# A change to a kernel

A Trainium2 kernel in raw Bass. Each change is traced through the code before it is run; then its result is given, and at the end why.

## The inputs

From the reference program:

~~~python
D_MODEL = 1024
BATCH = 1
SEQ = 512
DEPTH = 2
RMS_EPS = 1e-6
L2_EPS = 1e-6
CHUNK = 64
CONV_K = 4
GDN_HEADS = 4
GDN_DK = 128
GDN_DV = 128
HGRN_HEADS = 4
HGRN_DK = 128
HGRN_DV = 128
RET_HEADS = 4
RET_DK = D_MODEL // RET_HEADS
RET_DV = 2 * RET_DK
ROPE_BASE = 10000.0
N_GROUPS = 4
EXPERTS_PER_GROUP = 4
N_EXPERTS = N_GROUPS * EXPERTS_PER_GROUP
D_EXPERT = 256
TOP_K_INNER = 2
N_EVEN = (DEPTH + 1) // 2
N_ODD = DEPTH // 2
GDN_QK_W = GDN_HEADS * GDN_DK
GDN_V_W = GDN_HEADS * GDN_DV
GDN_CONV_W = 2 * GDN_QK_W + GDN_V_W
HGRN_K_W = HGRN_HEADS * HGRN_DK
HGRN_V_W = HGRN_HEADS * HGRN_DV
EVEN_SPLITS = (GDN_CONV_W, GDN_V_W, GDN_HEADS, GDN_HEADS, HGRN_K_W, HGRN_K_W, HGRN_V_W, HGRN_V_W)
EVEN_IN = sum(EVEN_SPLITS)
EVEN_MIX_W = GDN_V_W + HGRN_V_W
RET_QK_W = RET_HEADS * RET_DK
RET_V_W = RET_HEADS * RET_DV
ODD_SPLITS = (RET_QK_W, RET_QK_W, RET_V_W, RET_V_W)
ODD_IN = sum(ODD_SPLITS)
ODD_MIX_W = RET_V_W
kernel_name = 'hybrid_gdn_hgrn2_retnet_hmoe'
def setup_inputs(seed: int = 0) -> dict:
    key = jax.random.key(seed)
    ks = jax.random.split(key, 24)
    f32 = jnp.float32
    def normal(k, shape, scale):
        return scale * jax.random.normal(k, shape, f32)
    def gain(k, shape):
        return 1.0 + 0.02 * jax.random.normal(k, shape, f32)
    dt = jnp.exp(jax.random.uniform(ks[6], (N_EVEN, GDN_HEADS), f32, math.log(1e-3), math.log(1e-1)))
    return {
        'x': normal(ks[0], (BATCH, SEQ, D_MODEL), 1.0),
        'norm_mix_w': gain(ks[1], (DEPTH, D_MODEL)),
        'norm_ffn_w': gain(ks[2], (DEPTH, D_MODEL)),
        'even_w_in': normal(ks[3], (N_EVEN, D_MODEL, EVEN_IN), D_MODEL ** -0.5),
        'gdn_conv_w': normal(ks[4], (N_EVEN, CONV_K, GDN_CONV_W), CONV_K ** -0.5),
        'gdn_a_log': jnp.log(jax.random.uniform(ks[5], (N_EVEN, GDN_HEADS), f32, 1.0, 16.0)),
        'gdn_dt_bias': dt + jnp.log(-jnp.expm1(-dt)),
        'gdn_norm_w': gain(ks[7], (N_EVEN, GDN_DV)),
        'hgrn_lb_logits': normal(ks[8], (DEPTH + 1, HGRN_K_W), 0.1),
        'hgrn_norm_w': gain(ks[9], (N_EVEN, HGRN_DV)),
        'even_w_out': normal(ks[10], (N_EVEN, EVEN_MIX_W, D_MODEL), EVEN_MIX_W ** -0.5),
        'odd_w_in': normal(ks[11], (N_ODD, D_MODEL, ODD_IN), D_MODEL ** -0.5),
        'ret_norm_w': gain(ks[12], (N_ODD, RET_DV)),
        'odd_w_out': normal(ks[13], (N_ODD, ODD_MIX_W, D_MODEL), ODD_MIX_W ** -0.5),
        'router_c_w': normal(ks[14], (DEPTH, D_MODEL, N_GROUPS), D_MODEL ** -0.5),
        'router_c_b': normal(ks[15], (DEPTH, N_GROUPS), 0.01),
        'router_f_w': normal(ks[16], (DEPTH, D_MODEL, N_EXPERTS), D_MODEL ** -0.5),
        'router_f_b': normal(ks[17], (DEPTH, N_EXPERTS), 0.01),
        'moe_w_gate_up': normal(ks[18], (DEPTH, N_EXPERTS, D_MODEL, 2 * D_EXPERT), D_MODEL ** -0.5),
        'moe_w_down': normal(ks[19], (DEPTH, N_EXPERTS, D_EXPERT, D_MODEL), D_EXPERT ** -0.5),
        'final_norm_w': gain(ks[20], (D_MODEL,)),
    }
def setup_inputs(seed=0):
    import zlib
    import numpy as np
    out = dict(_drawn_inputs(seed))
    spreads = {}
    factors = {'hgrn_lb_logits': 8.0,
     'ret_norm_w': 4.38,
     'router_c_b': 4.778,
     'router_f_b': 4.415,
     'final_norm_w': 2.957}
    for name, (base, spread) in spreads.items():
        noise = np.random.default_rng([zlib.crc32(name.encode()), seed]).standard_normal(out[name].shape)
        drawn = base * np.exp(spread * noise) if base else spread * noise
        out[name] = jnp.asarray(drawn.astype(out[name].dtype))
    for name, factor in factors.items():
        out[name] = (out[name] * factor).astype(out[name].dtype)
    return out
~~~

## The kernel

This version passes the check below. Parts that the changes do not touch are left out, as marked.

~~~python
from contextlib import ExitStack
import concourse.bass as bass
from concourse import mybir
import numpy as np
F32 = mybir.dt.float32
F32R = mybir.dt.float32r
I32 = mybir.dt.int32
I8 = mybir.dt.int8
BF16 = mybir.dt.bfloat16
U32 = mybir.dt.uint32
ALU = mybir.AluOpType
ACT = mybir.ActivationFunctionType
AX = mybir.AxisListType
P = 128
SEQ = 512
DM = 1024
# ... lines 17 to 24 left out
NE = 16
NG = 4
EPG = 4
FE = 256
# ... lines 29 to 33 left out
SLOT_TILES = NE + 7
EMPTY = 4096.0
LEVELS = (1, 2, 4, 8, 16, 32)
DVE_LO = range(26, 36)
EVEN_COL = {"q": 0, "k": 512, "v": 1024, "z": 1536, "hq": 2056, "hf": 2568, "hi": 3080, "hg": 3592}
BLOCKS = [("even_in", n, EVEN_COL[n]) for n in ("q", "k", "v", "hf", "hi", "hq", "z", "hg")]
# ... lines 40 to 47 left out
MOE_PIECE = (4 * 10, 4 * 26 + 6 * NE)
NPIECE = 4 * len(BLOCKS) + 12 * NE
def first_piece(db):
    return 4 * db + (6 * NE if db >= MOE_AT[0] else 0)
# ... lines 52 to 54 left out
def splits_at(step):
# ... lines 56 to 58 left out
    if k == "part" and step[1] == 7:
        if step[3][0] == 0:
            return [first_piece(7) + 3] if step[2] == 0 else []
        return [first_piece(8) + step[2]]
    if k == "piece" or k == "part" and step[3][0] == 0:
        return [first_piece(step[1]) + step[2] + 3]
    return []
def dve_splits_at(step):
    k = step[0]
    if k == "part" and step[1] == 7:
        at = splits_at(step) if step[3][0] > 0 else {0: [first_piece(7) + 2], 1: [first_piece(7) + 3]}.get(step[2], [])
    elif k == "piece" or k == "part" and step[3][0] == 0:
        at = [first_piece(step[1]) + step[2] + 2]
    else:
        at = []
    return [i for i in at if i in DVE_LO]
def raw_slot(i):
    for m in MOE_PIECE:
# ... lines 77 to 88 left out
def rot_index(db):
    return [b for b, (_, w, _) in enumerate(BLOCKS) if isinstance(w, tuple) and w[0] in ("rq", "rk")].index(db)
def rotary(i):
    if any(m <= i < m + 6 * NE for m in MOE_PIECE):
        return False
    which = BLOCKS[i // 4 if i < MOE_PIECE[0] else (i - 6 * NE) // 4][1]
    return isinstance(which, tuple) and which[0] in ("rq", "rk")
def evac_engine(db):
    kind, which, _ = BLOCKS[db]
    return "dve" if kind.endswith("out") or isinstance(which, tuple) and which[0] != "rg" else "act"
def evac_count(db, t):
    return 4 * sum(evac_engine(b) == evac_engine(db) for b in range(db)) + t + 1
# ... lines 101 to 107 stand in the diff
    return {0: (0,), 1: (1, 2), 3: (3, 4), 5: (5, 6)}.get(c, ())
def schedule():
# ... lines 110 to 115 left out
    def part(db, kp, *ts):
        return ("part", db, kp, ts)
# ... lines 118 to 238 left out
def build(nc, a, out):
    ctx = ExitStack()
    with ctx:
        def sb(name, shape, dt=F32):
            return ctx.enter_context(nc.sbuf_tensor(name, shape, dt))
        def sem(name):
# ... lines 245 to 251 stand in the diff
        X = sb("x", [P, NT, DM])
        with nc.sbuf_tensor("overflow_x", [P, DM], F32) as over_xt:
            pass
        HTH = sb("hT_hi", [P, KD, SEQ], F32R)
        with nc.sbuf_tensor("overflow_y", [P, DM], F32) as over_yt:
            pass
        HTL = sb("hT_lo", [P, KD, SEQ], F32R)
# ... lines 259 to 268 left out
        S = sb("state", [P, 512])
# ... lines 270 to 275 left out
        idx = sb("slot_rows", [P, 2, SLOT_TILES], I32)
        cur = sb("cur_rows", [P, 4], U32)
        eid = sb("overflow_expert", [1, 8], I32)
        ps = ctx.enter_context(nc.psum_tensor("ps", [P, 8, 512], F32))
        def reg(off, n):
            return ar[:, off:off + n]
        def rounded(off, n):
            return ar_r[:, off:off + n]
        def v3(ap, k):
            return ap.rearrange("p (k n) -> p k n", k=k)
# ... lines 286 to 345 left out
        def rq_half(hh, c, low):
            return v3(rounded(0, 8192), 4)[:, 2 * c + low, DM + 512 * hh:DM + 512 * hh + 512]
# ... lines 348 to 351 left out
        def rat_half(J, low):
            return rounded(16384 + 1280 * low + (0, 512, 896, 1152)[J], SEQ - P * J)
# ... lines 354 to 374 left out
        def fin(T):
            return reg(DM * T, DM)
        zeros = reg(14336, 256).bitcast(BF16)
        hTf = v3(reg(0, 4096), 8)
        xg = v3(reg(7168, 2048), 2)
        ysb = v3(reg(9216, 2048), 2)
# ... lines 381 to 388 stand in the diff
        def squares(n):
            return reg(11264 if n else 7168, DM)
# ... lines 391 to 393 left out
        def s_(name):
            if name not in SEM:
                SEM[name] = sem(name)
            return SEM[name]
# ... lines 398 to 416 left out
        def in_turn(n, it):
            return n + 12 * (it if isinstance(it, int) else 2)
        def raw_loaded_at(n, it):
            if isinstance(it, int):
                return 16 * raw_load(in_turn(n, it))
            return it * 16 + 16 * (raw_load(in_turn(n, it)) - 2)
        def piece_src(i):
            for l in range(2):
                if MOE_PIECE[l] <= i < MOE_PIECE[l] + 6 * NE:
                    q = i - MOE_PIECE[l]
# ... lines 427 to 433 left out
            kind, which, c = BLOCKS[db]
# ... lines 435 to 448 left out
        def wait_lo(eng, i):
            eng.wait_ge(lo_dve if lo_by_dve(i) else lo_pool, lo_count(i))
# ... lines 451 to 518 left out
        RO = 12288
# ... lines 520 to 538 left out
        slots_u, slotA, slotB = (reg(RO + n, 8).bitcast(U32) for n in (1190, 1198, 2554))
# ... lines 540 to 558 left out
        w_early, w_slot, token_at = small[:, 420:428], small[:, 428:430], v3(small[:, 430:438], 2)
# ... lines 560 to 564 left out
        def overflow_sp(sp, l):
            n = overflow_flag(sp, l)
            with sp.If(n > 0):
                with sp.Fori(0, 7) as j:
                    sp.wait_ge(s_(f"ov_stored{l}"), j + 1)
# ... lines 570 to 573 left out
                    sp.dma_start(ovWg.rearrange("p k c -> p (k c)"), wg).then_inc(s_(f"ov_w{l}"), 16)
                    sp.dma_start(ovWd, wd).then_inc(s_(f"ov_w{l}"), 16)
# ... lines 576 to 580 left out
        def _(sp):
            def load_x(T):
                sp.dma_start(X[:, T, :], a["x"][0].rearrange("(T p) d -> T p d", p=P)[T]).then_inc(s_(f"x_loaded{T}"), 16)
            def load(i):
                before = raw_before(i)
                if before is not None:
                    wait_lo(sp, before)
                for l, m in enumerate(MOE_PIECE):
                    if i == m + NRAW:
                        sp.wait_ge(dense_ready, 4 * (MOE_AT[l] - 1))
                    if i == m + NRAW_MOE:
                        for q in range(2):
                            sp.wait_ge(s_(f"xg_loaded{q}"), 128 * l + 16)
                sp.dma_start(raw_at(i), piece_src(i)).then_inc(raw_loaded[RAW_SLOTS[i]], 16)
            load_x(0)
            sp.dma_start(ident[:, :], a["c_ident"]).then_inc(s_("ident_loaded"), 16)
# ... lines 597 to 607 left out
            with nc.allow_non_contiguous_dma(reason="one value of a head's norm weight per partition"):
                for dst, src in small_ones:
                    sp.dma_start(dst, src).then_inc(s_("consts_loaded"), 16)
            def moe_loads(l):
                m = MOE_PIECE[l]
                for i in range(m, m + 28):
                    load(i)
                with sp.Fori(2, NE // 2 - 1) as it:
                    for j in range(12):
                        n = m + 4 + j
                        sp.wait_ge(lo_dve, it * 12 + (lo_count(n) - 12))
                        sp.dma_start(raw_at(in_turn(n, it)), moe_src(l, it * 2, j // 6, j % 6))\
                            .then_inc(raw_loaded[RAW_SLOTS[in_turn(n, it)]], 16)
                for i in range(m + 88, m + 6 * NE):
                    load(i)
# ... lines 623 to 630 stand in the diff
                for T in range(1, NT):
                    sp.dma_start(YP[T], src[T]).then_inc(s_(f"yp_loaded{T}"), 16)
            for i in range(3, MOE_PIECE[0]):
                load(i)
            moe_loads(0)
            after = MOE_PIECE[0] + 6 * NE
# ... lines 637 to 639 left out
            overflow_sp(sp, 0)
            for i in range(after + 4, MOE_PIECE[1]):
                load(i)
            moe_loads(1)
            for i in range(MOE_PIECE[1] + 6 * NE, NPIECE):
                load(i)
            load_early_rows(1)
            overflow_sp(sp, 1)
            rows_out = out[0].rearrange("(T p) d -> T p d", p=P)
            for T in range(3):
                sp.wait_ge(s_("fin_dve"), T + 1)
                sp.dma_start(rows_out[T], fin(T)).then_inc(s_("out_stored"), 16)
            for hf in range(2):
                c = slice(512 * hf, 512 * hf + 512)
                sp.wait_ge(s_("fin_dve"), 4 + hf)
                sp.dma_start(rows_out[3][:, c], fin(3)[:, c]).then_inc(s_("out_stored"), 16)
            sp.wait_ge(s_("out_stored"), 16 * (NT + 1))
        @block.gpsimd
        def _(pool):
            L = Line(pool, "pool")
            def lo(i):
                if i >= NPIECE or lo_by_dve(i):
                    return
                pool.wait_ge(hi_done, i + 1)
                wait_spl_free(pool, i)
                pool.tensor_tensor(columns_of(i, wl[:, i % NSPL, :, :]), raw_columns(i), columns_of(i, wh[:, i % NSPL, :, :]).bitcast(F32),
                                   ALU.subtract).then_inc(lo_pool, 1)
# ... lines 667 to 679 left out
            def moe(l):
                m = MOE_PIECE[l]
                last_row = pool.to_reg(SEQ - 1)
                last_pair_row = pool.to_reg(2 * SEQ - 1)
# ... lines 684 to 687 left out
                def gather(par):
                    pool.indirect_dma_start(out=xg[:, par, :], out_offset=None, in_=hs_dram[l],
                                            in_offset=bass.IndirectOffsetOnAxis(ap=idx[:, 0, par:par + 1].bitcast(U32), axis=0),
                                            bounds_check=last_row, oob_is_err=False).then_inc(s_(f"xg_loaded{par}"), 16)
# ... lines 692 to 694 left out
                def gather_ahead(it, par):
                    pool.wait_ge(s_("xT_ready"), it * 4 + (32 * l + 2 * par + 2))
                    col = it * 2 + (2 + par)
                    col = slice(col, col + 1) if isinstance(col, int) else bass.ds(col, 1)
                    pool.tensor_copy(cur[:, par:par + 1], idx[:, 0, col].bitcast(U32)).then_inc(G, 1)
                def gather_now(it, par):
                    pool.indirect_dma_start(out=xg[:, par, :], out_offset=None, in_=hs_dram[l],
                                            in_offset=bass.IndirectOffsetOnAxis(ap=cur[:, par:par + 1], axis=0),
                                            bounds_check=last_row, oob_is_err=False).then_inc(s_(f"xg_loaded{par}"), 16)
                def scatter(it, par, g):
                    col = it * 2 + par
                    col = slice(col, col + 1) if isinstance(col, int) else bass.ds(col, 1)
                    pool.tensor_copy(cur[:, 2 + par:3 + par], idx[:, 1, col].bitcast(U32)).then_inc(G, 1)
# ... lines 708 to 710 left out
                    pool.indirect_dma_start(out=y2_dram[l], out_offset=bass.IndirectOffsetOnAxis(ap=cur[:, 2 + par:3 + par], axis=0),
                                            in_=ysb[:, par, :], in_offset=None,
                                            bounds_check=last_pair_row, oob_is_err=False).then_inc(s_(f"y_stored{par}"), 16)
# ... lines 714 to 720 left out
                def two_experts(it):
                    for par in range(2):
                        gather_ahead(it + 1, par)
                        pool.wait_ge(G, it * 4 + (28 * l + 2 * par + 3))
                        carry()
                        gather_now(it, par)
                        scatter(it, par, it * 4 + (28 * l + 2 * par + 4))
                        if par == 1 or not isinstance(it, int):
                            free_last(it, par)
                def late_experts():
                    pool.wait_ge(s_("w_stored"), 16 * (l + 1))
                    for e in range(2):
                        rows = idx[:, 1, LAST + e:LAST + e + 1].bitcast(U32)
# ... lines 734 to 747 stand in the diff
                    free_last(NE // 2 - 2, par)
                free_last(NE // 2 - 1, 0)
                n = overflow_flag(pool, l)
                with pool.If(n > 0):
# ... lines 752 to 759 left out
                    with pool.Fori(0, 7) as j:
                        pool.tensor_copy(cur[:, 0:1], idx[:, 0, bass.ds(j + NE, 1)].bitcast(U32)).then_inc(s_(f"ov_cur{l}"), 1)
# ... lines 762 to 764 left out
                        pool.indirect_dma_start(out=over_x, out_offset=None, in_=hs_dram[l],
                                                in_offset=bass.IndirectOffsetOnAxis(ap=cur[:, 0:1], axis=0),
# ... lines 767 to 773 stand in the diff
                                                bounds_check=last_pair_row, oob_is_err=False).then_inc(s_(f"ov_ydma{l}"), 16)
                        pool.wait_ge(s_(f"ov_ydma{l}"), j * 16 + 16)
                        pool.nop().then_inc(s_(f"ov_stored{l}"), 1)
                for i in range(4):
                    lo(m + 6 * NE + i)
# ... lines 779 to 787 left out
            for step in SCHEDULE:
                if step[0] in ("piece", "part", "rows"):
                    for i in splits_at(step):
                        lo(i)
# ... lines 792 to 795 left out
                elif step[0] == "outnorm":
                    lo(first_piece(step[2]) + 5)
# ... lines 798 to 810 left out
                elif step[0] == "evac" and BLOCKS[step[1]][1] and isinstance(BLOCKS[step[1]][1], tuple) and BLOCKS[step[1]][1][0] == "rg":
# ... lines 812 to 817 left out
        def _(act):
            A = Line(act, "act")
            dense_reads = [0]
            def hi(i):
# ... lines 822 to 825 left out
                act.activation(columns_of(i, wh[:, i % NSPL, :, :]), raw_columns(i), ACT.Copy).then_inc(hi_done, 1)
# ... lines 827 to 902 left out
            def load_wb(n):
# ... lines 904 to 906 left out
                act.dma_start(wb(n), NORM_W[n].rearrange("(a n) -> a n", a=1).broadcast_to([P, DM])).then_inc(s_("wb_loaded"), 16)
# ... lines 908 to 982 left out
            def evac(db, ts_=tuple(range(4))):
                kind, which, _c = BLOCKS[db]
# ... lines 985 to 1055 left out
            def moe(l):
                m = MOE_PIECE[l]
# ... lines 1058 to 1061 left out
                A(act.activation(small[:, 414:415], onec, ACT.Silu))
                used = s_("moe_used")
                def silu(E, par, count):
                    act.wait_ge(used, count)
                    act.activation(sg[:, par, :], ps[:, par, 0:FE], ACT.Silu).then_inc(s_("silu_done"), 1)
# ... lines 1067 to 1073 left out
                def expert(it, par):
                    E = it * 2 + (16 * l + par)
                    b = m + 4 + 6 * par
                    last = isinstance(it, int) and it == NE // 2 - 1
                    def hi_in(j):
# ... lines 1079 to 1081 left out
                        act.activation(wh[:, n % NSPL, :, :], raw_at(in_turn(n, it)), ACT.Copy).then_inc(hi_done, 1)
                    act.wait_ge(s_("aT_ready"), E + 1)
                    act.activation(HTH[:, 4 + par, 0:256], ps[:, 6, 0:256], ACT.Copy).then_inc(s_("aT_hi"), 1)
                    n0 = 0
                    if not last or par == 0:
# ... lines 1087 to 1090 left out
                        if not last:
                            xT_hi(l, it * 2 + (par + 2), par)
                        hi_in(7)
                    if last and par == 1:
                        hi(m + 6 * NE)
# ... lines 1096 to 1102 stand in the diff
                        if last:
                            act.activation(late_hi[:, par, c], ps[:, 2 + hf, :], ACT.Copy, scale=w_slot[:, par:par + 1]).then_inc(s_("y_read"), 1)
                            continue
                        act.activation(ysb[:, par, c], ps[:, 2 + hf, :], ACT.Copy).then_inc(s_("y_read"), 1)
                        if hf == 0:
                            hi_in(8)
# ... lines 1109 to 1115 stand in the diff
                    for par in range(2):
                        expert(it, par)
# ... lines 1118 to 1121 left out
                n = overflow_flag(act, l)
                with act.If(n > 0):
# ... lines 1124 to 1137 stand in the diff
                        act.dma_start(YP[T], src[T]).then_inc(s_(f"ov_w{l}"), 16)
            def xT_hi(l, e, par):
                for g in range(2):
                    act.wait_ge(s_("xT_ready"), e * 2 + (32 * l + g + 1))
                    act.activation(HTH[:, 2 * par + g, :], ps[:, 4 + g, :], ACT.Copy).then_inc(s_("xT_hi"), 1)
            act.dma_start(wb(0), NORM_W[0].rearrange("(a n) -> a n", a=1).broadcast_to([P, DM])).then_inc(s_("wb0_loaded"), 16)
# ... lines 1144 to 1146 left out
            for step in SCHEDULE:
# ... lines 1148 to 1160 left out
                elif k in ("piece", "part", "rows"):
# ... lines 1162 to 1199 left out
                elif k == "evac":
                    if step[1] in (8, 24):
# ... lines 1202 to 1204 left out
                        for dst, src in ((Lst, a["c_Lst"]), (iotas, a["c_iota"]),
# ... lines 1206 to 1208 left out
                                         (rw[:, :, 4:20], a["router_f_w"][l].rearrange("(k p) c -> p k c", p=P)),
                                         (nw, a["norm_ffn_w"][l].rearrange("(k p) -> p k", p=P)),
# ... lines 1211 to 1218 stand in the diff
                    h = step[1]
                    if h > 0:
# ... lines 1221 to 1224 left out
                elif k == "moe":
                    hi(MOE_PIECE[step[1]] + 3)
                    moe(step[1])
        @block.vector
        def _(dve):
            D = Line(dve, "dve")
# ... lines 1231 to 1236 stand in the diff
                lb3 = vec[:, 48:60]
                D(tt(lbs[:, 0:4], lb3[:, 0:4], lb3[:, 4:8], ALU.max))
# ... lines 1239 to 1245 left out
                D(ts(c1, lbs[:, 8:12], -0.5, 0.5, ALU.mult, ALU.add))
# ... lines 1247 to 1249 left out
            def combine(l, T, j):
                dve.wait_ge(s_("yp_second0" if T == 0 and j == 1 else f"yp_loaded{T}"), 16 * (l + 1))
# ... lines 1252 to 1258 stand in the diff
            def add_late(l, T):
                dve.wait_ge(s_("late_rows"), 4 * l + T + 1)
                b = late_banks(l, T)
                D(tt(v3(X[:, T, :], 2), v3(X[:, T, :], 2), ps[:, b:b + 2, :], ALU.add), s_(f"moe_added{l}"))
            def norm(n):
# ... lines 1264 to 1281 stand in the diff
                            combine(0, T + 1, 1)
                            add_late(0, T + 1)
                        lo_tiles(("hT", n, T), T)
                    return
                if n == 4:
                    def last(T):
# ... lines 1288 to 1290 left out
                    for T in (2, 3):
                        for j in range(2):
                            combine(1, T, j)
                        add_late(1, T)
                        last(T - 2)
                    last(2)
# ... lines 1297 to 1322 left out
            def outnorm(l, db):
                c0 = BLOCKS[db][2]
                def add(T):
                    dve.wait_ge(dense_ready, 4 * db + T + 1)
# ... lines 1327 to 1333 stand in the diff
                D(dve.memset(ones_b, 1.0))
# ... lines 1335 to 1351 left out
                D.read(dve.tensor_copy(hTf[:, 4:8, cols(NT - 1)], v3(tile(name), 4)), name)
                slots(l, 0)
            def lo_tiles(name, T):
                for g in range(2):
                    nm = name + (g,)
                    dve.wait_ge(s_("hT_hi_made"), hT_hi_count(nm))
                    hi, lo = (x[:, 4 * g:4 * g + 4, cols(T)] for x in ((HTH2, HTL2) if name[0:3] == ("yT", 1, 0) else (HTH, HTL)))
                    if name[0:2] == ("hT", 2):
                        for j in range(4):
                            k = 4 * g + j
                            ins = stt(lo[:, j, :], tile(nm)[:, cols(j)], nw1[:, k:k + 1], hi[:, j, :].bitcast(F32), ALU.mult, ALU.subtract)
# ... lines 1363 to 1366 left out
                    elif name[0:2] == ("yT", 0):
                        D.read(stt(lo, v3(tile(nm), 4), head_w[:, g:g + 1], hi.bitcast(F32), ALU.mult, ALU.subtract), nm)
                    else:
                        D.read(tt(lo, v3(tile(nm), 4), hi.bitcast(F32), ALU.subtract), nm)
# ... lines 1371 to 1494 left out
            def hgrn(step):
# ... lines 1496 to 1502 left out
                elif step[0] == "hlevel":
                    n = step[1]
                    s = LEVELS[n]
                    for pr in range(2):
                        tile_is_ready(dve, ("lv", n, pr))
                        got = tile(("lv", n, pr))[:, 0:256].rearrange("p (x b s) -> p x b s", x=8, s=s)
                        mask = lvmask[:, n, :].rearrange("p (b s) -> p b s", s=s).unsqueeze(1).broadcast_to([P, 8, CH // 2 // s, s])
                        D.read(dve.copy_predicated(halves(pair_of_hat(pr), s)[1], mask, got), ("lv", n, pr))
                        doubled(n + 1, pr)
            def hscan(c):
# ... lines 1513 to 1515 left out
                tile_is_ready(dve, ("hs", c))
# ... lines 1517 to 1524 stand in the diff
            def dense_read_by_act(db, t):
                dve.wait_ge(dense_read["act"], evac_count(db, t))
            def evac(db, ts_=tuple(range(4))):
                kind, which, c0 = BLOCKS[db]
                if which in ("q", "k", "v") :
                    dst = QF if which == "q" else convolved
                    for t in range(4):
# ... lines 1532 to 1535 left out
                        for j in (2, 1):
                            d = 3 - j
                            D(stt(o[:, d:SEQ], c[:, 0:SEQ - d], w[j], o[:, d:SEQ], ALU.mult, ALU.add))
                        D(stt(o[:, 3:SEQ], c[:, 0:SEQ - 3], w[0], o[:, 3:SEQ], ALU.mult, ALU.add), s_("conv_done"))
                elif which == "hf":
                    for t in range(4):
                        dense_read_by_act(db, t)
                        D(ts(HB[:, t, :], HK[:, t, :], c1[:, t:t + 1], c2[:, t:t + 1], ALU.mult, ALU.add))
                        D(ts(HK[:, t, :], HB[:, t, :], -1.0, 1.0, ALU.mult, ALU.add), s_("f_ready"))
# ... lines 1545 to 1551 left out
                elif kind == "odd_in" and which[0] in ("rq", "rk"):
# ... lines 1553 to 1623 left out
            def slots(l, G):
                Ts, n = slice(2 * G, 2 * G + 2), slice(4 * G, 4 * G + 4)
                dve.wait_ge(s_("r_pos"), 2 * l + G + 1)
                at = v3(place_at[:, 0:64], 4)[:, Ts, :]
# ... lines 1628 to 1634 left out
            def route(l):
# ... lines 1636 to 1643 left out
                for G in range(2):
# ... lines 1645 to 1647 left out
                    D(tt(sl8[:, Ts, :, :], oh[:, Ts, :, :], v3(logit[:, G, 8:40], 2).unsqueeze(2).broadcast_to([P, 2, 2, NE]), ALU.mult))
                D(dve.tensor_reduce(top, sl8, AX.X, ALU.add))
                D(tt(ed, top[:, :, 1], top[:, :, 0], ALU.subtract), s_("r_eexp"))
            def slot_rows(found, c, on):
                D(dve.tensor_reduce(rowf[:, c], v3(found, 2).rearrange("p j n -> p n j"), AX.X, ALU.add))
                D(dve.tensor_copy(idx[:, 1, c], rowf[:, c]))
                D(ts(idx[:, 0, c], idx[:, 1, c], 1, None, ALU.logical_shift_right), on)
            def overflow_slots(l):
                at = v3(place_at[:, 0:64], 4)
                D(stt(ovt, ovx[:, 0:NE], 128.0, past16, ALU.mult, ALU.add))
                D(stt(over, at, 128.0, bc_m(ovt), ALU.is_ge, ALU.mult))
                D(tt(slotv, at, bc_m(offs16), ALU.add))
                D(tt(slotv, slotv, over, ALU.add))
                D(tt(sl8, oh, slotv.unsqueeze(2).broadcast_to([P, 4, 2, NE]), ALU.mult))
                D(dve.tensor_reduce(slotf, sl8.rearrange("p T j e -> p (T j) e"), AX.X, ALU.add))
                D(dve.tensor_copy(slots_u, slotf))
            def overflow_hot():
                n7 = SLOT_TILES - NE
                D(ts(slotB, slots_u, P - 1, None, ALU.bitwise_and))
                D(ts(slotA, slots_u, 7, None, ALU.logical_shift_right))
                D(tt(hitA, iotaA[:, NE:SLOT_TILES].unsqueeze(1).broadcast_to([P, 8, n7]), slotA.unsqueeze(2).broadcast_to([P, 8, n7]), ALU.is_equal))
                D(tt(hotO.rearrange("p n (j e) -> p n j e", j=2), hitA.unsqueeze(2).broadcast_to([P, 8, 2, n7]),
                     tokv.rearrange("p (j n) -> p n j", j=2).unsqueeze(3).broadcast_to([P, 8, 2, n7]), ALU.mult))
                for n in (0, 4):
                    D(tt(hotB[:, n:n + 4, :], iotaB.unsqueeze(1).broadcast_to([P, 4, P]),
                         slotB[:, n:n + 4].unsqueeze(2).broadcast_to([P, 4, P]), ALU.is_equal), s_("r_hot"))
            def overflow_rows(l):
                dve.wait_ge(s_("r_rows"), 2 * l + 2)
                slot_rows(over_at, slice(NE, SLOT_TILES), None)
                D(tt(v3(cmp7, 7), bc_m(ovx[:, 1:NE + 1], 7), iota8[:, 0:7].unsqueeze(2).broadcast_to([P, 7, 16]), ALU.is_le))
                D(dve.tensor_reduce(eidf[:, 0:7], v3(cmp7, 7), AX.X, ALU.add))
                D(ts(eidf[:, 0:7], eidf[:, 0:7], float(NE - 1), None, ALU.min))
                D(dve.tensor_copy(eidf[:, 7:8], ovx[:, NE:NE + 1]))
                D(dve.tensor_copy(eid[:, :], eidf[0:1, :]), s_("slots_known"))
            def pair_weights(l):
                dve.wait_ge(s_("r_exp"), 2 * l + 2)
                D(dve.tensor_reduce(gp, r_a, AX.X, ALU.add))
                D(ts(mx, ed, 1.0, None, ALU.add))
                D(tt(gp, gp, mx, ALU.mult))
# ... lines 1687 to 1699 stand in the diff
            def xT_lo(l, e, par):
                for g in range(2):
                    dve.wait_ge(s_("xT_hi"), e * 2 + (32 * l + g + 1))
                    tt(HTL[:, 2 * par + g, :], ps[:, 4 + g, :], HTH[:, 2 * par + g, :].bitcast(F32), ALU.subtract).then_inc(s_("xT_lo"), 1)
            def moe(l):
                m = MOE_PIECE[l]
# ... lines 1706 to 1710 left out
                def gated(E, par):
                    dve.wait_ge(s_("silu_done"), E + 1)
                    tt(aact[:, par, :], sg[:, par, :], ps[:, par, FE:2 * FE], ALU.mult).then_inc(s_("act_done"), 1)
# ... lines 1714 to 1725 left out
                def expert(it, par):
                    E = it * 2 + (16 * l + par)
                    b = m + 4 + 6 * par
                    last = isinstance(it, int) and it == NE // 2 - 1
# ... lines 1730 to 1732 left out
                    if not last or par == 0:
# ... lines 1734 to 1736 left out
                        if not last:
                            xT_lo(l, it * 2 + (par + 2), par)
                        lo_in(b + 7, it)
                        if not last:
# ... lines 1741 to 1750 stand in the diff
                for par in range(2):
                    expert(NE // 2 - 1, par)
# ... lines 1753 to 1759 stand in the diff
            dve.memset(onec, 1.0).then_inc(s_("zeros_set"), 1)
            for sm, n in ((s_("act_done"), 2), (s_("xT_lo"), 2), (s_("aT_lo"), 1), (lo_dve, 4)):
# ... lines 1762 to 1830 left out
        def _(pe):
# ... lines 1832 to 1862 left out
            def late_rows(l, T):
                if T == 0:
                    pe.wait_ge(s_("slot_token_made"), 2 * (l + 1))
# ... lines 1866 to 2001 left out
            def hT_ready(db, t=NT - 1):
                last = {0: ("hT", 0), 8: ("yT", 0, 0), 10: ("hT", 2), 22: ("yT", 1, 0), 24: ("yT", 1, 1)}.get(db)
                if last:
                    tile_is_read(pe, last + (t, 1))
            def rows(db, t, kps=(0, 1, 2, 3)):
# ... lines 2007 to 2021 left out
            def piece(db, kp, part=tuple(range(NT))):
# ... lines 2023 to 2026 left out
                kind, which, _c = BLOCKS[db]
# ... lines 2028 to 2032 left out
                for t in part:
# ... lines 2034 to 2036 left out
                    for k2 in range(2):
                        k = 2 * kp + k2
                        first, last = kp == 0 and k2 == 0, kp == 3 and k2 == 1
# ... lines 2040 to 2283 left out
            def moe(l):
# ... lines 2285 to 2317 left out
                slots_to_rows(over_at, hotO, empty[:, 2 * NE - SLOT_TILES:SLOT_TILES], 4 * l + 2).then_inc(s_("r_rows"), 1)
                def expert(it, par):
                    E = it * 2 + (16 * l + par)
                    b = m + 4 + 6 * par
                    last = isinstance(it, int)
# ... lines 2323 to 2328 left out
                    if not last or par == 0:
# ... lines 2330 to 2333 left out
                        if not last:
                            xT(l, it * 2 + (par + 2), par, it * 16 + (base + 16))
                    pe.wait_ge(s_("aT_lo"), E + 2)
                    for hf in range(2):
                        sl = split_ready(b + n0 + hf, it)
                        pe.wait_ge(s_("y_read"), E * 2 + (hf + 1))
                        if last and par == 1:
# ... lines 2341 to 2345 left out
                with pe.Fori(0, NE // 2 - 1) as it:
# ... lines 2347 to 2351 left out
                with pe.If(n > 0):
                    pe.wait_ge(s_("xT_lo"), 32 * (l + 1) + 2)
                    with pe.Fori(0, 7) as j:
                        pe.wait_ge(s_(f"ov_x{l}"), j * 16 + 16)
                        pe.wait_ge(s_(f"ov_w{l}"), j * 32 + 32)
                        for g in range(2):
# ... lines 2358 to 2364 stand in the diff
                        pe.wait_ge(s_(f"ov_act{l}"), j + 1)
# ... lines 2366 to 2376 stand in the diff
            for step in SCHEDULE:
# ... lines 2378 to 2397 left out
                elif k == "rows":
                    if step[1] != MOE_AT[0]:
                        rows(*step[1:])
# ... lines 2401 to 2494 left out
~~~

## The check

Each version is built for the chip and then run in the instruction-level simulator with its race detector on. The run must end, and the outputs must be finite and agree with the reference within bounds. A version can fail by a data race, a semaphore race, a deadlock, NaN or inf, wrong values, a read of memory that it has not written, or a refusal by the build. The simulator fills memory that was never written with NaN and refuses most reads of bytes that still belong to an earlier tile.

## Change 1, to the kernel above

~~~diff
--- before.py
+++ after.py
@@ -101,7 +101,7 @@
 def h_count(n, T):
     return sum((NT, NT - 1, 0, NT - 1)[m] for m in range(n)) + T + 1
 def lo_by_dve(i):
-    return i in DVE_LO or any(m + 2 <= i < m + 6 * NE for m in MOE_PIECE) or first_piece(10) + 2 <= i < first_piece(10) + 4
+    return i in DVE_LO or any(m + 2 <= i < m + 6 * NE for m in MOE_PIECE)
 def lo_count(i):
     return sum(lo_by_dve(j) == lo_by_dve(i) for j in range(i + 1)) + 4 * lo_by_dve(i)
 def states_of(c):
@@ -245,7 +245,7 @@
             return ctx.enter_context(nc.semaphore(name))
         hs_dram = [nc.dram_tensor(f"hs{l}", (SEQ, DM), F32, kind="Internal").ap() for l in range(2)]
         w_dram = [nc.dram_tensor(f"w{l}", (2 * SEQ, 1), F32, kind="Internal").ap() for l in range(2)]
-        y2_dram = [nc.dram_tensor(f"y2{l}", (2 * SEQ, DM), F32, kind="Internal").ap() for l in range(2)]
+        y2_dram = [nc.dram_tensor("y2", (2 * SEQ, DM), F32, kind="Internal").ap()] * 2
         raw = sb("raw", [P, NRAW, 2, 512])
         wh = sb("wh", [P, NSPL, 2, 512], F32R)
         wl = sb("wl", [P, NSPL, 2, 512], F32R)
@@ -381,8 +381,8 @@
         sg = v3(reg(11264, 512), 2)
         aact = v3(reg(11776, 512), 2)
         LAST = NE - 2
-        YP = [reg(at, 2048).rearrange("p (j d) -> p j d", j=2) for at in (12288, 14336, 2048, 4096)]
-        no_rows = reg(15360, 1024)
+        YP = [reg(at, 2048).rearrange("p (j d) -> p j d", j=2) for at in (0, 2048, 4096, 14336)]
+        no_rows = reg(21760, 512)
         late_hi, late_lo = v3(rounded(9216, 2048), 2), v3(rounded(7168, 2048), 2)
         over_x, over_y = over_xt[:, :], over_yt[:, :]
         slot_token = [tokens[:, 512 * e:512 * e + 512] for e in range(2)]
@@ -623,8 +623,6 @@
             def load_early_rows(l):
                 for q in range(2):
                     sp.wait_ge(s_(f"y_stored{q}"), 112 * (l + 1))
-                sp.wait_ge(s_("late_ready"), 64 * (l + 1))
-                sp.wait_ge(s_("slot_token_made"), 2 * (l + 1))
                 src = y2_dram[l].rearrange("(T p j) d -> T p j d", p=P, j=2)
                 sp.dma_start(YP[0][:, 0, :], src[0][:, 0, :]).then_inc(s_("yp_loaded0"), 16)
                 sp.dma_start(YP[0][:, 1, :], src[0][:, 1, :]).then_inc(s_("yp_second0"), 16)
@@ -734,14 +732,10 @@
                         pool.indirect_dma_start(out=w_slot[:, e:e + 1], out_offset=None, in_=w_dram[l],
                                                 in_offset=bass.IndirectOffsetOnAxis(ap=rows, axis=0),
                                                 bounds_check=last_pair_row, oob_is_err=False).then_inc(s_("late_ready"), 16)
-                    for e in range(2):
-                        rows = idx[:, 1, LAST + e:LAST + e + 1].bitcast(U32)
-                        pool.indirect_dma_start(out=y2_dram[l], out_offset=bass.IndirectOffsetOnAxis(ap=rows, axis=0),
-                                                in_=no_rows, in_offset=None,
-                                                bounds_check=last_pair_row, oob_is_err=False).then_inc(s_("late_ready"), 16)
                 two_experts(0)
+                two_experts(1)
                 late_experts()
-                with pool.Fori(1, NE // 2 - 2) as it:
+                with pool.Fori(2, NE // 2 - 2) as it:
                     two_experts(it)
                 for par in range(2):
                     scatter(NE // 2 - 2, par, 28 * l + 27 + par)
@@ -767,7 +761,7 @@
                                                 bounds_check=last_row, oob_is_err=False).then_inc(s_(f"ov_x{l}"), 16)
                         pool.tensor_copy(cur[:, 2:3], idx[:, 1, bass.ds(j + NE, 1)].bitcast(U32)).then_inc(s_(f"ov_cur{l}"), 1)
                         pool.wait_ge(s_(f"ov_cur{l}"), j * 2 + 2)
-                        pool.wait_ge(s_(f"ov_y{l}"), j * 2 + 2)
+                        pool.wait_ge(s_(f"ov_by_act{l}"), j * 6 + 6)
                         carry()
                         pool.indirect_dma_start(out=y2_dram[l], out_offset=bass.IndirectOffsetOnAxis(ap=cur[:, 2:3], axis=0),
                                                 in_=over_y, in_offset=None,
@@ -1096,7 +1090,7 @@
                         hi(m + 6 * NE + 1)
                     act.wait_ge(s_("ysb_free"), E + 1)
                     if last:
-                        act.wait_ge(s_("late_ready"), 64 * (l + 1))
+                        act.wait_ge(s_("late_ready"), 32 * (l + 1))
                     for hf in range(2):
                         c = slice(512 * hf, 512 * hf + 512)
                         act.wait_ge(used, it * 12 + (6 * NE * l + 6 * par + 4 + n0 + hf + 1))
@@ -1109,7 +1103,7 @@
                 for n in range(4):
                     expert(*divmod(n, 2))
                     if n == 1:
-                        act.wait_ge(s_("slot_token_made"), 2 * (l + 1))
+                        act.wait_ge(s_("w_ready"), l + 1)
                         with nc.allow_non_contiguous_dma(reason="two weights of a token"):
                             act.dma_start(w_dram[l].rearrange("(T p j) o -> p T (j o)", p=P, j=2), v3(w12, 4)).then_inc(s_("w_stored"), 16)
                 with act.Fori(2, NE // 2 - 1) as it:
@@ -1124,14 +1118,14 @@
                     with act.Fori(0, 7) as j:
                         for g in range(2):
                             act.wait_ge(s_(f"ov_by_pe{l}"), j * 6 + (g + 1))
-                            act.activation(hTf[:, 4 * g:4 * g + 4, 0:P], v3(ps[:, 4 + g, :], 4), ACT.Copy).then_inc(s_(f"ov_xTr{l}"), 1)
+                            act.activation(hTf[:, 4 * g:4 * g + 4, 0:P], v3(ps[:, 4 + g, :], 4), ACT.Copy).then_inc(s_(f"ov_by_act{l}"), 1)
                         act.wait_ge(s_(f"ov_by_pe{l}"), j * 6 + 3)
-                        act.activation(sg[:, 0, :], ps[:, 0, 0:FE], ACT.Silu).then_inc(s_(f"ov_silu{l}"), 1)
+                        act.activation(sg[:, 0, :], ps[:, 0, 0:FE], ACT.Silu).then_inc(s_(f"ov_by_act{l}"), 1)
                         act.wait_ge(s_(f"ov_by_pe{l}"), j * 6 + 4)
-                        act.activation(hTf[:, 0:2, P:2 * P], ps[:, 6, 0:256].rearrange("p (k n) -> p k n", k=2), ACT.Copy).then_inc(s_(f"ov_aTr{l}"), 1)
+                        act.activation(hTf[:, 0:2, P:2 * P], ps[:, 6, 0:256].rearrange("p (k n) -> p k n", k=2), ACT.Copy).then_inc(s_(f"ov_by_act{l}"), 1)
                         for hf in range(2):
                             act.wait_ge(s_(f"ov_by_pe{l}"), j * 6 + (hf + 5))
-                            act.activation(over_y[:, 512 * hf:512 * hf + 512], ps[:, (1, 7)[hf], :], ACT.Copy).then_inc(s_(f"ov_y{l}"), 1)
+                            act.activation(over_y[:, 512 * hf:512 * hf + 512], ps[:, (1, 7)[hf], :], ACT.Copy).then_inc(s_(f"ov_by_act{l}"), 1)
                     act.wait_ge(s_(f"ov_stored{l}"), SLOT_TILES - NE + 1)
                     src = y2_dram[l].rearrange("(T p j) d -> T p j d", p=P, j=2)
                     for T in range(NT):
@@ -1211,8 +1205,14 @@
                                          (tokv, a["c_tok"]), (beaten_by, a["c_beat"])):
                             with nc.allow_non_contiguous_dma(reason="one value of a norm weight per partition and block"):
                                 act.dma_start(dst, src).then_inc(s_("router_loaded"), 16)
+                    if step[1] == 4:
+                        act.wait_ge(s_("y_cleared"), 16)
                     if not BLOCKS[step[1]][0].endswith("out"):
                         evac(step[1])
+                    if step[1] == 1:
+                        act.wait_ge(s_("no_rows_set"), 1)
+                        act.dma_start(y2_dram[0].rearrange("(p n) (k c) -> p (n k) c", p=P, c=512), no_rows.unsqueeze(1).broadcast_to([P, 16, 512]))\
+                            .then_inc(s_("y_cleared"), 16)
                 elif k == "yT":
                     yT(*step[1:])
                 elif k == "score":
@@ -1231,6 +1231,7 @@
             tt, ts, stt = dve.tensor_tensor, dve.tensor_scalar, dve.scalar_tensor_tensor
             def consts():
                 D(dve.memset(S[:, :], 0.0))
+                D(dve.memset(no_rows, 0.0), s_("no_rows_set"))
                 tile_is_ready(dve, "vec")
                 D.read(dve.tensor_copy(vec[:, :], tile("vec")[:, 0:60]), "vec")
                 D(dve.tensor_copy(lvmask[:, :, :], lv_raw))
@@ -1252,7 +1253,7 @@
                 D(stt(X[:, T, :], YP[T][:, j, :], w_early[:, 2 * T + j:2 * T + j + 1], X[:, T, :], ALU.mult, ALU.add))
             def late_low(l, e, hf):
                 c = slice(512 * hf, 512 * hf + 512)
-                dve.wait_ge(s_("late_ready"), 64 * (l + 1))
+                dve.wait_ge(s_("late_ready"), 32 * (l + 1))
                 dve.wait_ge(s_("y_read"), 32 * l + 31 + 2 * e + hf)
                 stt(late_lo[:, e, c], ps[:, 2 + hf, :], w_slot[:, e:e + 1], late_hi[:, e, c].bitcast(F32), ALU.mult, ALU.subtract)\
                     .then_inc(s_("late_low_made"), 1)
@@ -1264,18 +1265,16 @@
                 if n in (2, 4):
                     l = n // 2 - 1
                     combine(l, 0, 0)
-                    combine(l, 0, 1)
                     late_low(l, 1, 0)
                     late_low(l, 1, 1)
+                    combine(l, 0, 1)
+                    add_late(l, 0)
                     combine(l, 1, 0)
-                    add_late(l, 0)
                     combine(l, 1, 1)
                     add_late(l, 1)
                 if n == 2:
                     dve.wait_ge(s_("wb_loaded"), 32)
                     lo_tiles(("hT", n, 0), 0)
-                    for i in range(4):
-                        lo(first_piece(10) + i)
                     for T in range(1, NT):
                         if T + 1 < NT:
                             combine(0, T + 1, 0)
@@ -1327,7 +1326,6 @@
                     x = X[:, T, c0:c0 + 512]
                     D(tt(x, x, ps[:, T, :], ALU.add), dense_read["dve"])
                 dve.wait_ge(s_("router_loaded"), 144 * (l + 1))
-                D(dve.memset(no_rows, 0.0))
                 D(dve.memset(ar[:, 7168:9216], 0.0), s_("xg_cleared"))
                 D(tt(rw, rw, nw.unsqueeze(2).broadcast_to([P, KD, 20]), ALU.mult), s_("norm_w_applied"))
                 D(dve.tensor_copy(Lst_b, Lst))
@@ -1517,8 +1515,6 @@
                 tile_is_ready(dve, ("ho", c))
                 D.read(tt(S[:, :], Stmp[:, :], tile(("hs", c)), ALU.add), ("hs", c))
             def lo(i):
-                if not lo_by_dve(i):
-                    return
                 dve.wait_ge(hi_done, i + 1)
                 wait_spl_free(dve, i)
                 tt(wl[:, i % NSPL, :, :], raw_at(i), wh[:, i % NSPL, :, :].bitcast(F32), ALU.subtract).then_inc(lo_dve, 1)
@@ -1687,13 +1683,13 @@
                 w = v3(w12, 4)
                 D(dve.reciprocal(w[:, :, 0], gp))
                 D(tt(w[:, :, 1], w[:, :, 0], ed, ALU.mult))
-                D(dve.memset(w_slot, 0.0))
+                D(dve.memset(w_slot, 0.0), s_("w_ready"))
+            def slot_tokens():
                 D(ts(slotB, slotA, 1, None, ALU.logical_shift_right))
                 D(ts(w_early, slotB, LAST // 2, None, ALU.not_equal))
                 D(tt(w_early, w_early, w12, ALU.mult))
                 D(tt(token_at, idx[:, 0, LAST:NE].unsqueeze(2).broadcast_to([P, 2, NT]),
                      offs16[:, 0:NT].unsqueeze(1).broadcast_to([P, 2, NT]), ALU.subtract))
-            def slot_tokens():
                 for e in range(2):
                     D(tt(v3(slot_token[e], NT), iotaB.unsqueeze(1).broadcast_to([P, NT, P]),
                          token_at[:, e, :].unsqueeze(2).broadcast_to([P, NT, P]), ALU.is_equal), s_("slot_token_made"))
@@ -1741,10 +1737,10 @@
                             lo_in(b + 8, it)
                     if last:
                         late_low(l, 0, par)
+                    if last and par == 1:
+                        slot_tokens()
                 for n in range(4):
                     expert(*divmod(n, 2))
-                    if n == 0:
-                        slot_tokens()
                 with dve.Fori(2, NE // 2 - 1) as it:
                     for par in range(2):
                         expert(it, par)
@@ -1753,7 +1749,7 @@
                 n = overflow_flag(dve, l)
                 with dve.If(n > 0):
                     with dve.Fori(0, 7) as j:
-                        dve.wait_ge(s_(f"ov_silu{l}"), j + 1)
+                        dve.wait_ge(s_(f"ov_by_act{l}"), j * 6 + 3)
                         tt(aact[:, 0, :], sg[:, 0, :], ps[:, 0, FE:2 * FE], ALU.mult).then_inc(s_(f"ov_act{l}"), 1)
                     dve.wait_ge(s_(f"ov_w{l}"), 32 * (SLOT_TILES - NE) + 16 * NT)
             dve.memset(zeros, 0.0).then_inc(s_("zeros_set"), 1)
@@ -2358,7 +2354,7 @@
                             for q in range(4):
                                 ins = tr(ps[:, 4 + g, cols(q)], over_x[:, 4 * g + q:DM:KD], ident[:, :])
                             ins.then_inc(s_(f"ov_by_pe{l}"), 1)
-                        pe.wait_ge(s_(f"ov_xTr{l}"), j * 2 + 2)
+                        pe.wait_ge(s_(f"ov_by_act{l}"), j * 6 + 2)
                         for k in range(KD):
                             ins = mm(ps[:, 0, :], hTf[:, k, 0:P], ovWg[:, k, :], start=k == 0, stop=k == KD - 1)
                         ins.then_inc(s_(f"ov_by_pe{l}"), 1)
@@ -2366,11 +2362,12 @@
                         for k in range(2):
                             ins = tr(ps[:, 6, cols(k)], aact[:, 0, cols(k)], ident[:, :])
                         ins.then_inc(s_(f"ov_by_pe{l}"), 1)
-                        pe.wait_ge(s_(f"ov_aTr{l}"), j + 1)
+                        pe.wait_ge(s_(f"ov_by_act{l}"), j * 6 + 4)
                         for hf in range(2):
                             for k in range(2):
                                 ins = mm(ps[:, (1, 7)[hf], :], hTf[:, k, P:2 * P], ovWd[:, k, 512 * hf:512 * hf + 512], start=k == 0, stop=k == 1)
                             ins.then_inc(s_(f"ov_by_pe{l}"), 1)
+                    pe.wait_ge(s_(f"ov_by_act{l}"), 6 * (SLOT_TILES - NE))
             pe.wait_ge(s_("zeros_set"), 2)
             stay_warm(14)
             pe.wait_ge(s_("ident_loaded"), 16)
~~~

### Trace

1. Hunks in order.
 - `lo_by_dve` drops pieces `first_piece(10)+2` and `+3`.
 - `y2_dram` becomes one DRAM tensor for both layers.
 - `YP` moves to ar columns 0, 2048, 4096, 14336; `no_rows` moves to 21760..22271.
 - `load_early_rows` loses its waits on `late_ready` and `slot_token_made`.
 - Pool loses the two scatters of `no_rows`, and `two_experts(1)` moves before `late_experts()`.
 - The overflow semaphores `ov_xTr`, `ov_silu`, `ov_aTr`, `ov_y` merge into `ov_by_act`.
 - `late_ready` targets go from 64 to 32.
 - Act stores `w_dram` after `w_ready` instead of after `slot_token_made`.
 - Act clears y2 once after evac 1 and waits on `y_cleared` before evac 4.
 - DVE sets `no_rows` in `consts`, reorders the combines, drops four `lo` calls, and splits `pair_weights`; `slot_tokens` now runs at the end of `expert(7, 1)`.
 - PE waits for the last `ov_by_act`.

2. `lo` split. `first_piece(10)` is 40 + 96 = 136, which is `MOE_PIECE[0] + 6*NE`. Pool runs `lo(m + 6 * NE + i)` for i = 0..3 and skips only what `lo_by_dve` claims, so it now takes 138 and 139 too. `lo_count` and `wait_lo` derive from the same predicate, so counts follow. The DVE calls for 136..139 are gone together with its guard. Remaining DVE callers are partly left out; no double count is visible.

3. `ov_by_act`. Per trip Act adds 2 (xT), 1 (silu), 1 (aT), 2 (y) = 6. Trip 0 gives xT at 2, silu at 3, aT at 4, y at 6. Trip 3 gives 20, 21, 22, 24. Trip 6 gives 38, 39, 40, 42. Waits are `j*6+2`, `j*6+3`, `j*6+4`, `j*6+6`, and finally 6*7 = 42. One strictly FIFO engine makes every increment, so each threshold names one instruction. This is sound.

4. `late_ready`. Two `w_slot` gathers at 16 each make 32 per layer, and the two removed scatters made the other 32. Both Act and DVE wait 32*(l+1). The counts agree.

5. The y2 clear. Shape: 1024 x 1024 viewed with p = 128, n = 8, k = 2, c = 512 gives [128, 16, 512], with row steps merging at 512. The source repeats `no_rows` with step 0, which the Trainium skill's DMA page allows for a source. DVE's memset signals `no_rows_set` and Act waits for it. Act waits `y_cleared` at 16 before evac 4, ahead of any MoE scatter. What else lives at 21760 before evac 4 is left out.

6. Is stale y2 in layer 1 harmful? Rows belonging to experts 14 and 15 keep finite layer 0 rows or zeros. `w_early` is zero there through `not_equal`, so the product is zero. Layer 1 scatters come after layer 0's combines, which waited for the loads. No fault here.

7. `w_stored`. `w_ready` follows the writes of w12 and the memset of `w_slot` on DVE; Act then stores, and Pool waits `w_stored` before gathering into `w_slot`. The gather is ordered after the memset.

8. New place of `slot_tokens`. It executes `D(ts(slotB, slotA, 1, None, ALU.logical_shift_right))` and then `ts(w_early, slotB, ...)`. Addresses: RO = 12288, and slotB is `reg(RO + 2554, 8)`, columns 14842..14849. slotA is at 13486..13493. `YP[3]` is `reg(14336, 2048)`, columns 14336..16383. So YP[3] covers slotB entirely, while slotA lies outside every YP tile.

9. When does the DMA into YP[3] start? `load_early_rows` waits for `y_stored0` and `y_stored1` at 112*(l+1), that is seven scatters of 16 per parity: experts 0..13. The printed line numbers of the hunk and of the following `for T in range(1, NT)` join without a gap, so no other wait stands inside the function. Sp then issues YP[0], YP[1], YP[2], YP[3].

10. When does DVE write slotB? In layer 0, after `late_low(l, 0, 1)` in `expert(7, 1)`, which waits y_read 32: expert 14's outputs read by Act. Scatter 13 depends on y_read of expert 13 (value 28) only. Nothing it depends on includes DVE's work on expert 15. DVE for its part has no wait on `yp_loaded3` before `slot_tokens`; its first such waits are in `combine`, during the later norm.

11. Could another Sp wait order them? Before layer 0's call Sp runs loads of piece slots, some unseen. The `load` waits are for `lo_dve` or `lo_pool`. DVE's `lo` increments in the layer's MoE come from `lo_in`, ahead of the `slot_tokens` call placed last in `expert(7, 1)`. An increment made before the slotB write cannot order that write ahead of the DMA. For layer 1, `moe_loads(1)` likewise waits only on such splits, and `load_early_rows(1)` follows it and `range(MOE_PIECE[1] + 6 * NE, NPIECE)`. The special `dense_ready` and `xg_loaded` waits in `load` concern earlier phases.

12. The old order was closed by `sp.wait_ge(s_("slot_token_made"), 2 * (l + 1))`, and `slot_tokens` ran after expert 0. Both protections are gone. The late DVE write of slotB, and its read for `w_early`, have no order against the DMA write of YP[3]. If the DMA lands between the two, `w_early` is computed from y data; if DVE writes after the load, eight columns of YP[3] per partition are damaged.

13. The w12 read and `offs16` sit in regions whose addresses are left out; they may add further overlaps. The `tokens` base is left out as well, so YP[0] against `slot_token` is not decided. `add_late(l, 0)` before `combine(l, 1, 0)` only reorders additions to different X tiles. `late_rows` on PE still waits for `slot_token_made`, and DVE reaches it before the combines, so no cycle appears.

14. Weighing. The counting changes, the shared y2 and the clear hold on printed lines. The slotB / YP[3] overlap is unordered on every schedule, in both layers, on the normal path without overflow. The race detector is expected to report it before values are compared; wrong values are the weaker alternative. The forecast is a data race between Sp's YP[3] load and DVE's `slot_tokens`.

Verdict before the run: it fails with a data race (chance of passing: 6 in 100).

### Result

The version failed with a data race.

~~~text
RaceCondition: Single-core race (core 0)
WRITE(cur_rows) without proper synchronization with prior op READ(cur_rows) that updates y_stored1 to 16, but this WRITE only waited on y_stored1 >= 0.
Prior Instruction I-946 :  PL DMACopy out=[dt.float32@y2_set:[[1024, 1024], [1, 1024]]] in=[dt.float32@arena_set+10240:[[22528, 128], [1, 1024]], dt.uint32@cur_rows_set+3:[[4, 128], [1, 1]], R[Pool_val_1023_911]] queue=qPoolDynamic mode=Copy oob_is_err=False cce_op=AluOpType.bypass single_packet=False ant_dge_precooked=False  update:S[y_stored1]+=16
Current Instruction I-964 :  PL TensorCopy out=[dt.uint32@cur_rows_set+3:[[4, 128], [1, 1]]] in=[dt.uint32@slot_rows_set+26:[[46, 128], [1, 1]]]  update:S[pool_moe]++1
~~~

## Trying a fix

Both instructions use cur column 3. I-946 is the scatter of expert (0, 1), with y_stored1 going to 16. I-964 copies slot_rows+26, that is idx[:, 1, 3], for expert (1, 1). It waited only on y_stored1 >= 0. In two_experts, free_last runs for par 1 or for a register it. The change calls two_experts(1) with an integer, so free_last(1, 0) is skipped. Likely free_last waits for the preceding expert's scatter, here y_stored1, and frees ysb; its body is left out. Only (0, 0) has no predecessor, so the test must exempt just that one. A repair there restores the wait and its ysb_free count. Separately, steps 8 to 12 leave YP[3] over slotB unordered; Sp's slot_token_made wait must return, since slot_tokens now runs late.

~~~diff
--- before.py
+++ after.py
@@ -624,4 +624,5 @@
                 for q in range(2):
                     sp.wait_ge(s_(f"y_stored{q}"), 112 * (l + 1))
+                sp.wait_ge(s_("slot_token_made"), 2 * (l + 1))
                 src = y2_dram[l].rearrange("(T p j) d -> T p j d", p=P, j=2)
                 sp.dma_start(YP[0][:, 0, :], src[0][:, 0, :]).then_inc(s_("yp_loaded0"), 16)
@@ -724,5 +725,5 @@
                         gather_now(it, par)
                         scatter(it, par, it * 4 + (28 * l + 2 * par + 4))
-                        if par == 1 or not isinstance(it, int):
+                        if par == 1 or not isinstance(it, int) or it > 0:
                             free_last(it, par)
                 def late_experts():
~~~

The second edit makes free_last(1, 0) run before the next scatter rewrites column 3, as the register loop did, and restores the missing free. The first orders every YP load after both uses of slotB. DVE reaches slot_tokens without needing those loads, so no cycle is visible. The remaining risk is what occupies columns 0 to 2047, now YP[0], or 21760 onward, now no_rows: the tokens base and other tenants are left out. Chance of passing: 62 in 100.

The patched version passed the check.

The run confirms the two edits together; neither ran alone, and the patched version was not run on a chip. The patch cures the `cur` fault and orders slotB before the YP loads, giving up one removed wait and overlap of those loads with `slot_tokens`. "must return" says more than the printed lines show: for the slotB overlap alone, `slots_u`, columns 13478 to 13485, lies outside all four YP tiles and might serve in place of slotB in `slot_tokens`. The addresses of `w12`, `offs16` and `tokens` are left out, so whether the wait is needed for them is open. The try guessed the left-out body of `free_last`; the run supports the guess, since the added Sp wait does not order Pool's copy into `cur`.

## Why change 1 failed

The deciding rule is that a compute instruction's overwrite must be ordered after the completion of the DMA that reads the bytes, for example by its own wait on that DMA's semaphore or by an order that follows from such a wait. Before the change, pair 1 ran inside `pool.Fori(1, NE // 2 - 2)`, where `it` was no Python int, so the guard called `free_last` at both parities; with the Python int 1 it skips parity 0. The Trainium skill's GPSIMD page says that consecutive Pool instructions are no barrier between Q7 cores. Whether the DMA would still be reading the offsets at the overwrite, after the waits in between, is not settled here, so harm on a chip from this race itself is unclear (not run).

The trace in hindsight. The trace reached the outcome by a wrong cause: its steps never follow `two_experts(1)` or `free_last`; only step 1 lists the move. Step 14, "expected to report it", is false: the message names `cur_rows`, not the arena bytes under slotB. Step 10, "expert 13 (value 28)", is false: `late_low` waits for 31 at expert 14's first half, so `y_read` stands at 30 after expert 13. The slotB overlap of steps 8 to 12 recounts correctly (14842 to 14849 inside 14336 to 16383), but no run showed it, and the patched version orders it. Steps 2, 5 and 13 left unseen lines open.

To carry over. When an iteration is peeled from a hardware loop into Python, re-evaluate each guard on the loop variable, such as `isinstance(it, int)`, for the new integer, and list the waits and increments that iteration loses.
